# A change to a kernel

A Trainium2 kernel in raw Bass. Each change is traced through the code before it is run; then its result is given, and at the end why.

## The inputs

From the reference program:

~~~python
D_MODEL = 1024
BATCH = 1
SEQ = 512
DEPTH = 2
DEC_BATCH = 8
DEC_SEQ = 1
PAST_LEN = 2048
PAGE_SIZE = 128
N_A_LAYERS = DEPTH // 2
N_B_LAYERS = DEPTH - N_A_LAYERS
HEAD_DIM = 64
D_MEM = D_MODEL // 4
N_MEM_HEADS = D_MEM // HEAD_DIM
N_MEM_TOK = 256
D_RNN = D_MODEL - D_MEM
N_LRU_BLOCKS = D_RNN // HEAD_DIM
LRU_BLOCK = D_RNN // N_LRU_BLOCKS
CONV_W = 4
LRU_C = 8.0
N_HEADS = D_RNN // HEAD_DIM
N_KV_GROUPS = 4
HEADS_PER_GROUP = N_HEADS // N_KV_GROUPS
CMP_LEN = 32
CMP_STRIDE = 16
CMP_HID = 2 * HEAD_DIM
SEL_LEN = 64
N_SEL = 16
WINDOW = 512
N_BUCKETS = 32
MAX_DISTANCE = 1024
N_GROUPS = 4
EXPERTS_PER_GROUP = 8
N_EXPERTS = N_GROUPS * EXPERTS_PER_GROUP
D_EXPERT = 128
TOP_K_IN_GROUP = 2
ALPHA = (2 * DEPTH) ** 0.25
BETA = (8 * DEPTH) ** -0.25
Q_BLOCK = 128
LN_EPS = 1e-5
NEG = -1e30
FORCE = 1e9
SCALE = HEAD_DIM ** -0.5
D_IN_A = 2 * D_RNN + D_MEM
D_IN_B = N_HEADS * HEAD_DIM + 3 * N_HEADS + D_MEM
D_KV_SHARED = 3 * 2 * N_KV_GROUPS * HEAD_DIM
~~~

The reference program's inputs, by name, type and shape:

~~~text
x_prompt: float32 [1, 512, 1024]
x_sample: float32 [8, 1, 1024]
mem_prompt: float32 [1, 256, 1024]
cache_cmp_kv: float32 [160, 128, 2, 4, 64]
cache_slc_kv: float32 [160, 128, 2, 4, 64]
cache_win_kv: float32 [8, 512, 2, 4, 64]
cache_mem_kv: float32 [2, 8, 256, 2, 4, 64]
state_lru_h: float32 [1, 8, 768]
state_conv: float32 [1, 8, 3, 768]
page_table: int32 [8, 16]
w_in_a: float32 [1, 1024, 1792]
conv_w: float32 [1, 4, 768]
conv_b: float32 [1, 768]
w_rg: float32 [1, 12, 64, 64]
b_rg: float32 [1, 768]
w_ig: float32 [1, 12, 64, 64]
b_ig: float32 [1, 768]
lru_lambda: float32 [1, 768]
w_in_b: float32 [1, 1024, 1060]
w_kv_shared: float32 [1024, 1536]
cmp_pe: float32 [2, 32, 64]
cmp_w1: float32 [2, 2048, 128]
cmp_b1: float32 [2, 128]
cmp_w2: float32 [2, 128, 64]
rel_bias: float32 [32, 12]
w_mem_kv: float32 [2, 1024, 512]
w_out: float32 [2, 1024, 1024]
ln1_g: float32 [2, 1024]
ln1_b: float32 [2, 1024]
ln2_g: float32 [2, 1024]
ln2_b: float32 [2, 1024]
w_router_g: float32 [2, 1024, 4]
b_router_g: float32 [2, 4]
w_router_e: float32 [2, 1024, 32]
b_router_e: float32 [2, 32]
w_exp_gate: float32 [2, 32, 1024, 128]
w_exp_up: float32 [2, 32, 1024, 128]
w_exp_down: float32 [2, 32, 128, 1024]
~~~

## The kernel

This version passes the check below. Parts that the changes do not touch are left out, as marked.

~~~python
import math
from contextlib import ExitStack
import numpy as np
import concourse.bass as bass
from concourse import mybir
F32 = mybir.dt.float32
I32 = mybir.dt.int32
ALU = mybir.AluOpType
ACT = mybir.ActivationFunctionType
AX = mybir.AxisListType
P = 128
D = 1024
KT = D // P
T = 512
B = 8
TOK = T + B
HALF = TOK // 2
QT = T // P
# ... lines 19 to 21 left out
GRP = 4
HPG = 3
NH = GRP * HPG
# ... lines 25 to 28 left out
NCP = 31
NREL = NCP + 8 * (QT - 1)
# ... lines 31 to 35 left out
EPG = 8
MEM = 256
ALPHA = 4 ** 0.25
SCALE = 0.125
# ... lines 40 to 42 left out
ROWS = B * NH
# ... lines 44 to 47 left out
C_KV = C_MOE0 + 3 * UNITS
# ... lines 49 to 60 left out
    _n += _w
NPK = _n
# ... lines 63 to 81 stand in the diff
def build(nc, dr):
    ctx = ExitStack()
    with ctx:
        def sb(name, shape, dt=F32):
            return ctx.enter_context(nc.sbuf_tensor("sb_" + name, shape, dt))
        def sem(name):
            return ctx.enter_context(nc.semaphore(name))
        ring = sb("ring", [P, RING, D])
        X = sb("X", [P, KT, TOK])
        R = sb("R", [P, KT, TOK])
        MIX = sb("MIX", [P, KT, TOK])
        compK = sb("compK", [P, B, 2, P])
        compV = sb("compV", [P, B, 256])
        memK = sb("memK", [P, 2, 2, MEM])
        memV = sb("memV", [P, 2, 2, 256])
# ... lines 97 to 99 left out
        ident = sb("ident", [P, P])
# ... lines 101 to 107 left out
        pages = sb("pages", [1, P], I32)
        b1e = sb("b1e", [P, 2])
        slot_i = sb("slot_i", [P, NRT], I32)
# ... lines 111 to 117 stand in the diff
        arena = sb("arena", [P, AR])
        PS = ctx.enter_context(nc.psum_tensor("PS", [P, 8, 512], F32))
        def ar(off, *dims):
            n = int(np.prod(dims))
            assert off + n <= AR, (off, dims)
            v = arena[:, off:off + n]
            if len(dims) == 1:
                return v
            names = "abcde"[:len(dims)]
            pat = f"p ({' '.join(names)}) -> p {' '.join(names)}"
            return v.rearrange(pat, **{names[i]: dims[i] for i in range(1, len(dims))})
        def pcol(name, i, n=1):
            a = PK[name][0] + i
            return pk[:, a:a + n]
# ... lines 132 to 139 left out
        rrow = Mf[0:NH, 2100:2740]
        cmpB = ar(22500, NREL, NH)
# ... lines 142 to 148 left out
        qT = ar(0, 6, TOK)
        mq1 = ar(3120, 2, TOK)
        KT_ = {"slc": ar(4160, 2, TOK), "win": ar(5200, 2, TOK)}
        VT_ = {"slc": ar(6240, 5, 256), "win": ar(7520, 5, 256)}
        kcT = ar(8800, 2, NCP)
        vcp = ar(8864, 256)
        gates = ar(9120, 5, 36)
# ... lines 156 to 171 left out
        vrow_parts = [(0, 0, B, Mf[0:1, 0:2048]), (1, 0, 6, Mf[0:1, 2048:3584]), (1, 6, B, Mf[0:1, 3640:4152])]
        def vrow(i, b):
            for part, b0, b1, v in vrow_parts:
# ... lines 175 to 184 stand in the diff
        sg = [ar(P * i, P) for i in range(2)]
        hidm = [ar(256 + P * i, P) for i in range(2)]
# ... lines 187 to 221 left out
        w1_in = sem("w1_in")
# ... lines 223 to 226 left out
        lin_act = sem("lin_act")
        lin_dve = sem("lin_dve")
        tab_ready = sem("tab_ready")
        tab_moved = sem("tab_moved")
# ... lines 231 to 243 left out
        at_done = sem("at_done")
        u2_done = sem("u2_done")
# ... lines 246 to 260 stand in the diff
        os_turned = sem("os_turned")
        sv_land = [sem("sv_land0"), sem("sv_land1")]
# ... lines 263 to 269 left out
        ds_t, ds_pt, ds_o, ds_out = sem("ds_turned"), sem("ds_moved"), sem("ds_values"), sem("ds_out")
# ... lines 271 to 315 left out
        stores = sem("stores")
        dve_chain = sem("dve_chain")
        def at_least(eng, s, v):
            if not (isinstance(v, int) and v <= 0):
                eng.wait_ge(s, v)
# ... lines 321 to 328 left out
        both = [(0, HALF), (HALF, HALF)]
        tiles5 = [(i * P, P) for i in range(QT)] + [(T, B)]
        def halves(ap):
            return ap.rearrange("p (h t) -> p h t", h=2)
        FILLS = ([("mem", 0)] * 4 + [("mem", 1)] * 4 + [("slck", b) for b in range(B)] +
                 [("wink", 0), ("wink", 4), ("winv", 0), ("winv", 4)] + [("slcv", b) for b in range(B)])
        F_SLCK, F_WINK, F_WINV, F_SLCV = 8, 16, 18, 20
        def fill_landed(eng, f):
# ... lines 337 to 339 left out
            eng.wait_ge(kv_land[f % 2], sum(256 if FILLS[g][0][:3] == "slc" else 16 for g in range(f % 2, f + 1, 2)))
        mem_half = [Rf[:, 2048 * i:2048 * i + 2048].rearrange("p (b x) -> p b x", b=4) for i in range(2)]
        ring4 = ring[:, 0:4, :].rearrange("p s x -> p (s x)")
# ... lines 343 to 385 stand in the diff
            js = range(8 * half, 8 * half + 8)
            pgs = [eng.value_load(pages[0:1, bass.ds(b * PAGES + j, 1)], min_val=0, max_val=NPOOL - 1) for j in js]
            eng.wait_ge(kv_used, max(f - 1, 8) if f < F_SLCV else {0: 8, 1: F_WINV + 1}.get(f - F_SLCV, f - 1))
# ... lines 389 to 397 left out
        def _(sp):
# ... lines 399 to 486 left out
            sp.dma_start(TH, bass.AP(tensor=rows.tensor, offset=rows.offset + 127,
                                     ap=[[NH * 640 - 1, P], [640, NH], [1, T]])).then_inc(th_in, 16)
# ... lines 489 to 491 left out
            sp.wait_ge(os_turned, 1)
            for c in range(C_OUT1, C_MOE1):
                load_chunk(c)
# ... lines 495 to 501 stand in the diff
            pool.dma_start(dr["rd_rows"], dram_rows(dr["rd"].rearrange("(o h) m -> o (h m)", o=1), P)
                           ).then_inc(rd_stored, 16)
            lin_moved(pool, 8)
            pool.dma_start(dr["o_memk"], memK[:]).then_inc(stores, 16)
# ... lines 506 to 511 stand in the diff
            pool.dma_start(dr["o_xr"], xtail[:]).then_inc(stores, 16)
            pool.wait_ge(lru_done, 1)
            pool.dma_start(dr["o_h"], rT[:, :, T - 1:TOK]).then_inc(stores, 16)
# ... lines 515 to 556 left out
        def _(pe):
# ... lines 558 to 654 left out
            def sample_mem(layer):
# ... lines 656 to 673 left out
                for b in range(B):
                    if b % 4 == 0:
                        fill_landed(pe, f + 2 + b // 4)
                    for kt in range(2):
                        for pair in range(2):
                            n = b * 4 + pair * 2
                            mm = pe.matmul(PS[:, 6, n:n + 2],
                                           mem_half[b // 4][:, b % 4, kt * 256 + pair * P:kt * 256 + pair * P + P],
                                           PTM[layer][:, kt, n:n + 2], start=(n == 0 and kt == 0),
# ... lines 683 to 731 stand in the diff
                    for k in range(KT):
# ... lines 733 to 739 left out
            def moe(layer):
# ... lines 741 to 825 left out
                for rt in range(NRT):
# ... lines 827 to 829 left out
                    for k in range(KT):
                        mm = pe.transpose(PS[:, 2 * (rt % 2) + k // 4, (k % 4) * RT:(k % 4) * RT + RT],
                                          rows_tm[rt][0:RT, k * P:k * P + P], ident[0:RT, 0:RT])
                    mm.then_inc(fin_ready, 1)
            pe.wait_ge(gate_sig, 12)
# ... lines 835 to 841 stand in the diff
            norm(0)
# ... lines 843 to 924 left out
            for b in range(B):
# ... lines 926 to 934 left out
                if b % 4 == 3:
# ... lines 936 to 956 stand in the diff
            norm(2)
# ... lines 958 to 960 left out
        def _(act):
            act.dma_start(memT, dr["memT"]).then_inc(mem_in, 16)
            for dst, src in CONSTS:
                act.dma_start(dst, src).then_inc(const_in, 16)
            act.dma_start(w1p, dr["w1p"]).then_inc(w1_in, 16)
# ... lines 966 to 968 left out
            def move(out, in_, scale=1.0):
                return act.activation(out, in_, ACT.Copy, scale=scale)
            for c in range(8):
                bank = unit_ready(c)
# ... lines 973 to 1001 left out
            for c in range(C_INA, C_OUT0):
# ... lines 1003 to 1009 left out
                else:
                    move(halves(mq0[:, n - 12, :]), src, SCALE).then_inc(lin_act, 1)
            for n in range(12):
                act.wait_ge(gmm_done, n + 1)
                b0 = 4 + 2 * (n % 2)
                act.activation(halves((rT, iT)[n // 6][:, n % 6, :]), PS[:, b0:b0 + 2, 0:HALF], ACT.Sigmoid,
                               bias=pcol("brg" if n < 6 else "big", n % 6)).then_inc(gate_sig, 1)
# ... lines 1017 to 1020 left out
            for t in range(RNN):
                act.wait_ge(u2_done, t + 1)
                act.activation(MIX[:, t, :], MIX[:, t, :], ACT.Sqrt, scale=-1.0).then_inc(sq_done, 1)
            def sample_mem(layer):
# ... lines 1025 to 1061 stand in the diff
                    act.activation(MIX[:, :, a:a + m], R[:, :, a:a + m], ACT.Square).then_inc(sqr_ready, 1)
                for hf, (a, m) in enumerate(both):
# ... lines 1064 to 1067 left out
                for k in range(KT):
                    act.activation(X[:, k, :], R[:, k, :], ACT.Identity, bias=pcol(b, 8 * (n // 2) + k),
                                   scale=pcol(g, 8 * (n // 2) + k)).then_inc(x_ready, 1)
# ... lines 1071 to 1112 left out
            for n in range(12):
                bank = unit_ready(C_KV + n)
                br, kv, pair = n // 4, (n // 2) % 2, n % 2
                src = PS[:, bank:bank + 2, 0:HALF]
                if br == 0:
                    move(halves(cmpT[:, kv, pair, :]), src).then_inc(lin_act, 1)
                elif kv == 0:
                    move(halves(KT_[("", "slc", "win")[br]][:, pair, :]), src).then_inc(lin_act, 1)
                else:
                    v = VT_[("", "slc", "win")[br]]
                    move(v[:, 0:QT, pair * P:pair * P + P], PS[:, bank, :].rearrange("p (t x) -> p t x", t=QT))
                    move(v[0:B, QT, pair * P:pair * P + P], PS[0:B, bank + 1, 0:P]).then_inc(lin_act, 1)
# ... lines 1125 to 1131 stand in the diff
            act.activation(gates[0:B, QT, :], PS[0:B, bank + 1, 0:36], ACT.Sigmoid).then_inc(lin_act, 1)
            lin_moved(act, lin_index[C_INB + 8] + 1)
            act.dma_start(dr["gd"], gates[0:B, QT, :]).then_inc(g_stored, 16)
            for kv in range(2):
                act.wait_ge(cp_h, kv + 1)
                act.activation(hgp[:, kv].rearrange("p g c -> p (g c)"), PS[:, 4 + 2 * kv, 0:GRP * NCP],
                               ACT.Gelu_apprx_tanh, bias=b1e[:, kv:kv + 1]).then_inc(cp_g, 1)
            act.wait_ge(g_stored, 16)
            act.dma_start(g96[0:ROWS], dr["gd"].rearrange("b (h x) -> (b h) x", x=3)).then_inc(g96_in, 16)
# ... lines 1141 to 1145 left out
            act.activation(Lc[0:ROWS, 0:NC], Lc[0:ROWS, 0:NC], ACT.Exp, bias=st[0:ROWS, 4:5],
                           accum_out=st[0:ROWS, 5:6]).then_inc(dc_exp, 1)
# ... lines 1148 to 1150 left out
            act.activation(L96[0:ROWS, 0:PAST + 1], L96[0:ROWS, 0:PAST + 1], ACT.Exp, bias=st[0:ROWS, 8:9],
                           accum_out=st[0:ROWS, 9:10]).then_inc(ds_exp, 1)
            act.wait_ge(ds_max, 2)
            act.activation(Lw[0:ROWS, 0:T + 1], Lw[0:ROWS, 0:T + 1], ACT.Exp, bias=st[0:ROWS, 12:13],
                           accum_out=st[0:ROWS, 13:14]).then_inc(ds_exp, 1)
# ... lines 1156 to 1160 left out
        def _(dve):
            chain = [0]
            def link(ins):
                chain[0] += 1
                ins.then_inc(dve_chain, 1)
                dve.wait_ge(dve_chain, chain[0])
            dve.memset(onesD[:], 1.0 / D).then_inc(memset_done, 1)
            dve.memset(tabx[32:33, :], NEG).then_inc(memset_done, 1)
            dve.wait_ge(const_in, 16 * len(CONSTS))
            lam = pcol("lam", 0, 6)
            s = [sp8[:, i, :] for i in range(6)]
# ... lines 1172 to 1188 stand in the diff
            link(dve.tensor_scalar(s[3], s[1], 2.0, None, ALU.add))
            link(dve.reciprocal(s[4], s[3]))
# ... lines 1191 to 1240 left out
            def sample_queries(layer):
                z, q = QZM[layer], (mq0, mq1)[layer]
                link(dve.memset(z, 0.0))
                for h2 in range(2):
                    r0 = 64 * h2
                    for pair in range(2):
                        v = z[r0:r0 + 64].rearrange("p (b x) -> p b x", x=68)
                        ins = dve.tensor_copy(v[:, :, pair * 34 + h2:pair * 34 + h2 + 1],
                                              q[r0:r0 + 64, pair, T:TOK].rearrange("p (b o) -> p b o", o=1))
                return ins
            def sample_mem(layer):
# ... lines 1252 to 1262 left out
                for h2 in range(2):
                    r0 = 64 * h2
# ... lines 1265 to 1315 stand in the diff
                    bank = lin_bank(c0 + m)
                    dve.scalar_tensor_tensor(out=halves(R[:, m, :]), in0=halves(X[:, m, :]), scalar=ALPHA,
                                             in1=PS[:, bank:bank + 2, 0:HALF], op0=ALU.mult, op1=ALU.add
# ... lines 1319 to 1490 left out
            for g2 in range(2):
                for odd in range(2):
                    for kv in range(2):
                        ins = dve.tensor_copy(cmpZ[64 * odd:64 * odd + 64, kv, g2:GRP:2, :],
                                              cmpT[64 * g2:64 * g2 + 64, kv, :, odd:T:2])
            ins.then_inc(z_done, 1)
            dve.wait_ge(cp_o, 1)
            dve.tensor_copy(kcT, PS[:, 4, P:P + 2 * NCP].rearrange("p (a c) -> p a c", a=2)).then_inc(cp_done, 1)
            dve.wait_ge(cp_o, 2)
            dve.tensor_copy(vcp[0:NCP], PS[0:NCP, 5, P:P + 256]).then_inc(cp_done, 1)
            lin_moved(dve, lin_index[C_OUT1])
            link(dve.memset(QZ, 0.0))
            for g2 in range(2):
                r0 = 64 * g2
# ... lines 1505 to 1512 stand in the diff
            dve.wait_ge(dc_s, 1)
            r = slice(0, ROWS)
            s1 = lambda i: st[r, i:i + 1]
            link(dve.tensor_tensor(Lc[r, 0:NC], PS[r, 6, 0:NC], bias96[0:ROWS, 31:31 + 16 * (NC - 1) + 1:16], ALU.add))
            dve.tensor_reduce(s1(4), Lc[r, 0:NC], AX.X, ALU.max, negate=True).then_inc(dc_max, 1)
# ... lines 1518 to 1567 left out
            dve.tensor_copy(OS[0:NH].rearrange("p (a x) -> p a x", a=4), PS[0:NH, 0:4, :]).then_inc(os_moved, 1)
            dve.wait_ge(th_in, 16)
# ... lines 1570 to 1586 stand in the diff
            router(1)
# ... lines 1588 to 1594 left out
def one_hot(dist, rows):
    at = np.where(dist < 0, 32, bucket(dist))
# ... lines 1597 to 1622 left out
    for layer in range(2):
# ... lines 1624 to 1637 left out
    valid = (np.arange(P) >= 31).astype(np.float32)[:, None]
# ... lines 1639 to 1696 left out
    dr = {k: nc.dram_tensor(k, list(v.shape), mybir.dt.from_np(v.dtype), kind="ExternalInput").ap()
          for k, v in dram.items()}
# ... lines 1699 to 1706 left out
    mem = np.stack([np.stack([tokens(o["o_memk"][:, layer]),
                              o["o_memv"][:, layer].transpose(1, 0, 2).reshape(MEM, 256)], axis=1)
                    for layer in range(2)]).reshape(2, 1, MEM, 2, 4, HD)
# ... lines 1710 to 1714 left out
    slc, win = rows
# ... lines 1716 to 1723 left out
~~~

## The check

Each version is built for the chip and then run in the instruction-level simulator with its race detector on. The run must end, and the outputs must be finite and agree with the reference within bounds. A version can fail by a data race, a semaphore race, a deadlock, NaN or inf, wrong values, a read of memory that it has not written, or a refusal by the build. The simulator fills memory that was never written with NaN and refuses most reads of bytes that still belong to an earlier tile.

## Change 1, to the kernel above

~~~diff
--- before.py
+++ after.py
@@ -63,19 +63,32 @@
 ROWC = 2 * NSB + EGRP + EPG
 RK_UP, RK_128, RK_8, RK_T4, RK_T5, RK_TOK = 0, 104, 232, 240, 244, 249
 NRK = RK_TOK + NRT
-def attention_jobs():
-    jobs = [(0, qt, "mem", h) for qt in range(QT) for h in range(4)]
+def attention_duos():
+    duos = [(0, qt, "mem", pair, 0) for qt in range(QT) for pair in range(2)]
     for qt in range(QT):
-        for h in range(NH):
-            jobs += [(1, qt, br, h) for br in ("cmp", "slc", "win")]
-        jobs += [(1, qt, "mem", h) for h in range(4)]
-    return jobs
-JOBS = attention_jobs()
-L_JOBS = [range(0, 16), range(16, len(JOBS))]
-VALUE_JOBS = [16 + 18 * b + 12 for b in range(B)]
+        duos += [(1, qt, "nsa", pair, hh) for pair in range(2) for hh in range(HPG)]
+        duos += [(1, qt, "mem", pair, 0) for pair in range(2)]
+    return duos
+DUOS = attention_duos()
+L_DUOS = [range(0, 8), range(8, len(DUOS))]
+VALUE_DUOS = [8 + 3 + 3 * b for b in range(B)]
+S_ORDER = [{"nsa": ["slc", "win", "cmp"], "mem": ["mem"]}, {"nsa": ["slc", "cmp", "win"], "mem": ["mem"]}]
+E_ORDER = {"nsa": [("slc", 0), ("slc", 1), ("win", 0), ("win", 1), ("cmp", 0), ("cmp", 1)],
+           "mem": [("mem", 0), ("mem", 1)]}
+T_ORDER = {"nsa": [("slc", 0), ("slc", 1), ("win", 0), ("win", 1), ("cmp", 0)], "mem": [("mem", 0), ("mem", 1)]}
+A_ORDER = {"nsa": ["slc", "win", "cmp"], "mem": ["mem"]}
+B_ORDER = {"nsa": ["slc", "win"], "mem": ["mem"]}
+def count_through(order, d, what):
+    return sum(len(order[DUOS[i][2]]) for i in range(d)) + order[DUOS[d][2]].index(what) + 1
+def count_all(order, d):
+    return sum(len(order[DUOS[i][2]]) for i in range(d + 1))
 def bcast(ap, at, n):
     dims = [list(x) for x in ap.ap]
     dims.insert(at + 1, [0, n])
+    return bass.AP(tensor=ap.tensor, offset=ap.offset, ap=dims)
+def spread(ap, at, step, n):
+    dims = [list(x) for x in ap.ap]
+    dims.insert(at + 1, [step, n])
     return bass.AP(tensor=ap.tensor, offset=ap.offset, ap=dims)
 def dram_rows(ap, n):
     return bass.AP(tensor=ap.tensor, offset=ap.offset, ap=[[0, n]] + [list(x) for x in ap.ap][1:])
@@ -111,7 +124,7 @@
         tok_i = sb("tok_i", [P, SLOTS], I32)
         place_i = sb("place_i", [1, SLOTS], I32)
         st = sb("st", [P, 64])
-        jst = sb("jst", [P, 4, 8])
+        jst = sb("jst", [P, 4, 3, 6])
         sp8 = sb("sp8", [P, 6, 6])
         xtail = sb("xtail", [P, RNN, 3 + B])
         AR = 23988
@@ -175,10 +188,14 @@
                 if part == i and b0 <= b < b1:
                     return v[:, (b - b0) * 256:(b - b0) * 256 + 256]
         TH = ar(10800, NH, T)
-        Sb = [ar(16944 + 512 * i, T) for i in range(2)]
-        Pb = [ar(17968 + 512 * i, T) for i in range(2)]
-        PTb = [ar(18992 + 512 * i, T) for i in range(2)]
-        mixTM = [ar(20016 + 1024 * i, D) for i in range(2)]
+        compVf = compV[:, :, :].rearrange("p b x -> p (b x)")
+        compKf = compK[:, :, :, :].rearrange("p b a c -> p (b a c)")
+        P_MEM0 = [ar(16944 + 512 * i, 2, MEM) for i in range(3)]
+        PT_MEM0 = ar(18480, 2, MEM)
+        P_ROWS = [v.rearrange("p (x h k) -> p x h k", x=2, h=2) for v in (ar(16944, 2048), ar(18992, 2048), compVf)]
+        PT_ROWS = compKf.rearrange("p (x h k) -> p x h k", x=2, h=2)
+        P_CMP = [ar(9312 + 64 * i, 2, 32) for i in range(3)]
+        PT_CMP = ar(9504, 2, P)
         QZM = [ar(20272, 544), ar(12432, 544)]
         LM = [ar(21296, MEM), ar(17072, MEM)]
         PTM = [ar(21552, 2, MROWS), ar(17328, 2, MROWS)]
@@ -246,15 +263,15 @@
         sq_done = sem("sq_done")
         lru_done = sem("lru_done")
         bd_in = sem("bd_in")
-        s_done = sem("s_done")
+        s_done = [sem("s_done_low"), sem("s_done_high")]
         max_done = sem("max_done")
         exp_done = sem("exp_done")
+        scaled = sem("scaled")
         pt_ready = sem("pt_ready")
-        pt_done = sem("pt_done")
+        pt_act = sem("pt_act")
+        pt_dve = sem("pt_dve")
         v_done = sem("v_done")
-        o_done = sem("o_done")
-        mt_ready = sem("mt_ready")
-        mt_done = sem("mt_done")
+        o_moved = sem("o_moved")
         kv_land = [sem("kv_land0"), sem("kv_land1")]
         sv_added = sem("sv_added")
         os_moved = sem("os_moved")
@@ -343,43 +360,52 @@
         OS = ring[:, 4:6, :].rearrange("p s x -> p (s x)")
         def kv_buf(f):
             return (ring4, Rf[:, 0:4096])[f % 2] if f >= F_SLCV else (Rf[:, 0:4096], kvb1)[f % 2]
-        def job_tiles(j):
-            layer, qt, br, h = JOBS[j]
-            return {"cmp": 1, "mem": 2}.get(br, qt + 1)
-        def job_nk(j):
-            layer, qt, br, h = JOBS[j]
+        def duo_nk(d, br):
+            layer, qt, kind, pair, hh = DUOS[d]
             return {"cmp": NCP, "mem": MEM}.get(br, (qt + 1) * P)
-        def job_place(j):
-            layer, qt, br, h = JOBS[j]
-            qs = slice(qt * P, qt * P + P)
+        def duo_tiles(d, br):
+            nk = duo_nk(d, br)
+            return [(a, min(P, nk - a)) for a in range(0, nk, P)]
+        def duo_scores(d, br, half):
+            layer, qt, kind, pair, hh = DUOS[d]
+            qs, r0 = slice(qt * P, qt * P + P), 64 * half
             if br == "mem":
-                r0, pair = 64 * (h % 2), h // 2
                 return (mq0, mq1)[layer][r0:r0 + 64, pair, qs], memK[r0:r0 + 64, layer, pair, :]
-            g, hh = divmod(h, HPG)
-            r0, pair = 64 * (g % 2), g // 2
             q = qT[r0:r0 + 64, pair * HPG + hh, qs]
             if br == "cmp":
                 return q, kcT[r0:r0 + 64, pair, :]
-            return q, KT_[br][r0:r0 + 64, pair, 0:job_nk(j)]
-        def job_value(j, kt):
-            layer, qt, br, h = JOBS[j]
-            g = h // HPG
+            return q, KT_[br][r0:r0 + 64, pair, 0:duo_nk(d, br)]
+        def duo_bank(d, br, half):
+            if br == "cmp":
+                return PS[:, 7, 32 * half:32 * half + NCP]
+            return PS[:, {"win": 2}.get(br, 0) + half, 0:duo_nk(d, br)]
+        def duo_probs(d, br, half):
+            if DUOS[d][0] == 0:
+                return P_MEM0[d % 3][:, half, :]
+            if br == "cmp":
+                return P_CMP[d % 3][:, half, 0:NCP]
+            return P_ROWS[d % 3][:, 1 if br == "win" else 0, half, 0:duo_nk(d, br)]
+        def duo_turned(d, br, half):
+            if DUOS[d][0] == 0:
+                return PT_MEM0[:, half, :]
+            if br == "cmp":
+                return PT_CMP[:, half, :]
+            return PT_ROWS[:, 1 if br == "win" else 0, half, :]
+        def duo_value(d, br, half, kt):
+            layer, qt, kind, pair, hh = DUOS[d]
+            a = 128 * pair + 64 * half
             if br == "mem":
-                return memV[:, layer, kt, h * 64:h * 64 + 64]
+                return memV[:, layer, kt, a:a + 64]
             if br == "cmp":
-                return vcp[0:NCP, g * 64:g * 64 + 64]
-            return VT_[br][:, kt, g * 64:g * 64 + 64]
-        def job_column(j):
-            layer, qt, br, h = JOBS[j]
-            if br == "mem":
-                return (0 if layer == 0 else 768) + h * 64
-            g, hh = divmod(h, HPG)
-            return ((g // 2) * HPG + hh) * P + 64 * (g % 2)
-        def last_job(layer, qt):
-            return max(j for j in L_JOBS[layer] if JOBS[j][1] == qt)
-        LASTS = {last_job(layer, qt): (layer, qt) for layer in range(2) for qt in range(QT)}
-        def turns_before(layer, qt):
-            return QT + 2 * qt if layer else qt
+                return vcp[0:NCP, a:a + 64]
+            return VT_[br][:, kt, a:a + 64]
+        def duo_head(d, half):
+            layer, qt, kind, pair, hh = DUOS[d]
+            return (2 * pair + half) * HPG + hh
+        def duo_col(d, br, half):
+            return half if br == "mem" else 3 * half + ("cmp", "slc", "win").index(br)
+        def duo_out(d):
+            return PS[:, 6, 0:128]
         def half_fill(eng, f, half):
             kind, b = FILLS[f]
             buf = kv_buf(f).rearrange("p (j x) -> p j x", j=PAGES)
@@ -495,7 +521,6 @@
             moe_loads(1)
         @block.gpsimd
         def _(pool):
-            pool.dma_start(dr["o_winold"], dr["winnat"][:, 1:, :]).then_inc(stores, 16)
             pool.wait_ge(tab_moved, 1)
             pool.dma_start(dr["rd"], rrow).then_inc(rd_stored, 16)
             pool.wait_ge(rd_stored, 16)
@@ -506,6 +531,8 @@
             pool.dma_start(dr["o_memv"], memV[:]).then_inc(stores, 16)
             pool.wait_ge(const_in, 16 * len(CONSTS))
             pool.dma_start(dr["o_st"], pcol("st", 0, 144)).then_inc(stores, 16)
+            pool.wait_ge(w1_in, 16)
+            pool.dma_start(dr["o_winold"], dr["winnat"][:, 1:, :]).then_inc(stores, 16)
             pool.wait_ge(tab_ready, 4)
             pool.dma_start(wbd, dr["wbd"]).then_inc(bd_in, 16)
             pool.wait_ge(conv_done, RNN)
@@ -683,49 +710,84 @@
                                            stop=(b == 7 and kt == 1), skip_group_check=True)
                     if b % 4 == 3:
                         mm.then_inc(kv_used, 1)
-            def job_s(j):
-                at_least(pe, exp_done, j - 1)
-                q, k = job_place(j)
-                pe.matmul(PS[:, j % 2, 0:job_nk(j)], q, k, start=True, stop=True).then_inc(s_done, 1)
-            def job_t(j):
-                pe.wait_ge(exp_done, j + 1)
-                at_least(pe, pt_done, j - 1)
-                for kt in range(job_tiles(j)):
-                    n = min(P, job_nk(j) - kt * P)
-                    mm = pe.transpose(PS[0:n, 2 + j % 2, kt * P:kt * P + P], Pb[j % 2][:, kt * P:kt * P + n], ident[:])
+            def duo_s(d, br, half):
+                if d >= 1 and DUOS[d - 1][2] == "mem":
+                    pe.wait_ge(exp_done, count_all(E_ORDER, d - 1))
+                elif d >= 1:
+                    held = {"mem": ("slc", half), "cmp": ("cmp", 1)}.get(br, (br, half))
+                    pe.wait_ge(max_done, count_through(E_ORDER, d - 1, held))
+                q, k = duo_scores(d, br, half)
+                if br == "cmp" and half == 0:
+                    pe.wait_ge(s_done[1], count_through(S_ORDER[1], d, "cmp"))
+                pe.matmul(duo_bank(d, br, half), q, k, start=True, stop=True).then_inc(s_done[half], 1)
+            def duo_t(d, br, half):
+                pe.wait_ge(scaled, count_through(E_ORDER, d, (br, half)))
+                if half == 0:
+                    at_least(pe, pt_act, count_through(A_ORDER, d, br) - 1)
+                else:
+                    at_least(pe, pt_dve, count_through(B_ORDER, d, br) - 1)
+                for i, (a, n) in enumerate(duo_tiles(d, br)):
+                    mm = pe.transpose(PS[0:n, 4 + half, a:a + P], duo_probs(d, br, half)[:, a:a + n], ident[:])
+                if br == "cmp":
+                    pe.wait_ge(scaled, count_through(E_ORDER, d, ("cmp", 1)))
+                    mm = pe.transpose(PS[0:NCP, 4, P:2 * P], duo_probs(d, br, 1), ident[:])
                 mm.then_inc(pt_ready, 1)
-            def job_v(j):
-                pe.wait_ge(pt_done, j + 1)
-                at_least(pe, o_done, j - 1)
-                last = job_tiles(j) - 1
-                for kt in range(last + 1):
-                    n = min(P, job_nk(j) - kt * P)
-                    mm = pe.matmul(PS[:, 4 + j % 2, 0:64], PTb[j % 2][0:n, kt * P:kt * P + P], job_value(j, kt),
-                                   start=(kt == 0), stop=(kt == last))
-                mm.then_inc(v_done, 1)
-            def mix_t(layer, qt):
-                pe.wait_ge(o_done, last_job(layer, qt) + 1)
-                for h in range(1 + layer):
-                    at_least(pe, mt_done, turns_before(layer, qt) + h)
-                    for t in range(4 if layer else 2):
-                        mm = pe.transpose(PS[:, 6, t * P:t * P + P],
-                                          mixTM[qt % 2][:, (4 * h + t) * P:(4 * h + t) * P + P], ident[:])
-                    mm.then_inc(mt_ready, 1)
+            def duo_v(d, br, first=False, last=False):
+                pe.wait_ge(pt_act, count_through(A_ORDER, d, br))
+                if br != "cmp":
+                    pe.wait_ge(pt_dve, count_through(B_ORDER, d, br))
+                if first:
+                    at_least(pe, o_moved, d)
+                tiles = duo_tiles(d, br)
+                for kt, (a, n) in enumerate(tiles):
+                    for half in range(2):
+                        r0 = 64 * half
+                        mm = pe.matmul(duo_out(d)[r0:r0 + 64], duo_value(d, br, half, kt),
+                                       duo_turned(d, br, half)[0:n, a:a + P], start=(first and kt == 0),
+                                       stop=(last and kt == len(tiles) - 1))
+                if last:
+                    mm.then_inc(v_done, 1)
+            def duo_step(d, ds, selected_values):
+                old, new = d - 2, d + 1
+                olds = DUOS[old][2] if old in ds else None
+                news = DUOS[new][2] if new in ds else None
+                if olds:
+                    br = "slc" if olds == "nsa" else "mem"
+                    duo_t(old, br, 0)
+                    if selected_values:
+                        at_least(pe, sv_added, sum(v < d for v in VALUE_DUOS))
+                        if d == VALUE_DUOS[-1] + 2:
+                            pe.wait_ge(ds_out, 1)
+                    duo_t(old, br, 1)
+                if news == "mem":
+                    duo_s(new, "mem", 0)
+                    duo_s(new, "mem", 1)
+                elif news:
+                    duo_s(new, "slc", 0)
+                    duo_s(new, "slc", 1)
+                if olds == "nsa":
+                    duo_t(old, "win", 0)
+                    duo_t(old, "win", 1)
+                    duo_v(old, "slc", first=True)
+                elif olds:
+                    duo_v(old, "mem", first=True, last=True)
+                if news == "nsa":
+                    duo_s(new, "win", 0)
+                    duo_s(new, "cmp", 1)
+                    duo_s(new, "win", 1)
+                    duo_s(new, "cmp", 0)
+                if olds == "nsa":
+                    duo_t(old, "cmp", 0)
+                    duo_v(old, "win")
+                    duo_v(old, "cmp", last=True)
+                if selected_values and d in VALUE_DUOS:
+                    selected_values(VALUE_DUOS.index(d))
+                if selected_values and d == VALUE_DUOS[-1] + 1:
+                    turn_samples()
             def prompt_attention(layer, selected_values=None):
-                js = L_JOBS[layer]
-                for j in range(js.start, js.stop + 4):
-                    if selected_values and j in VALUE_JOBS:
-                        selected_values(VALUE_JOBS.index(j))
-                    if selected_values and j == VALUE_JOBS[-1] + 8:
-                        turn_samples()
-                    if j in js:
-                        job_s(j)
-                    if j - 1 in js:
-                        job_t(j - 1)
-                    if j - 2 in js:
-                        job_v(j - 2)
-                    if j - 4 in js and j - 4 in LASTS:
-                        mix_t(*LASTS[j - 4])
+                ds = L_DUOS[layer]
+                for d in range(ds.start - 1, ds.stop + 2):
+                    duo_step(d, ds, selected_values)
             def norm(n):
                 pe.wait_ge(*((acc_done, 2 * NRT * (n // 2 + 1)) if n % 2 else (lin_dve, KT * (n // 2 + 1))))
                 for hf, (a, m) in enumerate(both):
@@ -835,7 +897,7 @@
             sample_mem(0)
             pe.wait_ge(dm_out, 1)
             prompt_attention(0)
-            pe.wait_ge(mt_done, QT)
+            pe.wait_ge(o_moved, L_DUOS[0].stop)
             pe.wait_ge(lru_done, 1)
             for c in range(C_OUT0, C_MOE0):
                 fm_unit(c, MIX, both)
@@ -936,21 +998,20 @@
                     mm.then_inc(kv_used, 1)
             def selected_values(b):
                 fill_landed(pe, F_SLCV + b)
-                at_least(pe, sv_added, b - 1)
                 v = kv_buf(F_SLCV + b).rearrange("p (j x) -> p j x", j=PAGES)
-                out = PS[0:NH, 7, (b % 2) * 256:(b % 2) * 256 + 256]
+                out = PS[0:NH, 5, 0:256]
                 for t in range(PAGES):
                     mm = values(out, PTs[:, t], v[:, t, :], b, start=(t == 0), stop=(t == PAGES - 1))
                 mm.then_inc(kv_used, 1)
             def turn_samples():
                 pe.wait_ge(sv_added, B)
                 for n in range(2 * B):
-                    mm = pe.matmul(PS[:, 7, n * NH:n * NH + NH], OS[0:NH, n * P:n * P + P], ident[0:NH, 0:NH],
+                    mm = pe.matmul(PS[:, 5, n * NH:n * NH + NH], OS[0:NH, n * P:n * P + P], ident[0:NH, 0:NH],
                                    start=True, stop=True)
                 mm.then_inc(os_turned, 1)
             pe.wait_ge(os_moved, 1)
             prompt_attention(1, selected_values)
-            pe.wait_ge(mt_done, 3 * QT)
+            pe.wait_ge(o_moved, L_DUOS[1].stop)
             pe.wait_ge(ds_out, 1)
             for c in range(C_OUT1, C_MOE1):
                 fm_unit(c, MIX, both)
@@ -1025,37 +1086,52 @@
                 act.wait_ge(dm_max, 1 + layer)
                 act.activation(LM[layer][0:MROWS], PS[0:MROWS, 7, 0:MEM], ACT.Exp, bias=st[0:MROWS, 0:1],
                                accum_out=st[0:MROWS, 1:2]).then_inc(dm_exp, 1)
-            def job_exp(j):
-                act.wait_ge(max_done, j + 1)
-                at_least(act, pt_ready, j - 1)
-                nk = job_nk(j)
-                src = PS[:, j % 2, 0:nk] if JOBS[j][2] == "mem" else Sb[j % 2][:, 0:nk]
-                act.activation(Pb[j % 2][:, 0:nk], src, ACT.Exp, bias=jst[:, j % 4, 1:2],
-                               accum_out=jst[:, j % 4, 2:3]).then_inc(exp_done, 1)
-            def job_pt(j):
-                act.wait_ge(pt_ready, j + 1)
-                at_least(act, v_done, j - 1)
-                n, w = min(P, job_nk(j)), P * job_tiles(j)
-                move(PTb[j % 2][0:n, 0:w], PS[0:n, 2 + j % 2, 0:w]).then_inc(pt_done, 1)
-            def mix_move(layer, qt):
-                qs = slice(qt * P, qt * P + P)
-                if layer == 0:
-                    act.wait_ge(mt_ready, qt + 1)
-                    move(MIX[:, 6:8, qs], PS[:, 6, 0:MEM].rearrange("p (t x) -> p t x", t=2)).then_inc(mt_done, 1)
+            def duo_exp(d, br, half):
+                order = E_ORDER[DUOS[d][2]]
+                n = count_through(E_ORDER, d, (br, half))
+                act.wait_ge(max_done, n)
+                c = duo_col(d, br, half)
+                src = duo_bank(d, br, half) if br == "mem" else duo_probs(d, br, half)
+                act.activation(duo_probs(d, br, half), src, ACT.Exp, scale=1.0 if br == "mem" else -1.0,
+                               bias=jst[:, d % 4, 0, c:c + 1], accum_out=jst[:, d % 4, 1, c:c + 1]
+                               ).then_inc(exp_done, 1)
+            def duo_turned_act(d, br):
+                act.wait_ge(pt_ready, count_through(T_ORDER, d, (br, 0)))
+                at_least(act, v_done, d)
+                if br == "cmp":
+                    move(PT_CMP[0:NCP], PS[0:NCP, 4, 0:2 * P].rearrange("p (h q) -> p h q", h=2)).then_inc(pt_act, 1)
                 else:
-                    for i in range(2):
-                        act.wait_ge(mt_ready, turns_before(layer, qt) + i + 1)
-                        move(MIX[:, 4 * i:4 * i + 4, qs], PS[:, 6, :].rearrange("p (t x) -> p t x", t=4)
-                             ).then_inc(mt_done, 1)
+                    nk = duo_nk(d, br)
+                    move(duo_turned(d, br, 0)[:, 0:nk], PS[:, 4, 0:nk]).then_inc(pt_act, 1)
+            def duo_move(d):
+                layer, qt, kind, pair, hh = DUOS[d]
+                act.wait_ge(v_done, d + 1)
+                m = 6 + pair if kind == "mem" else pair * HPG + hh
+                move(MIX[:, m, qt * P:qt * P + P], duo_out(d)).then_inc(o_moved, 1)
             def prompt_attention(layer):
-                js = L_JOBS[layer]
-                for j in range(js.start, js.stop + 4):
-                    if j in js:
-                        job_exp(j)
-                    if j - 1 in js:
-                        job_pt(j - 1)
-                    if j - 4 in js and j - 4 in LASTS:
-                        mix_move(*LASTS[j - 4])
+                ds = L_DUOS[layer]
+                for d in range(ds.start, ds.stop + 3):
+                    kind = DUOS[d][2] if d in ds else None
+                    olds = DUOS[d - 2][2] if d - 2 in ds else None
+                    if kind:
+                        duo_exp(d, *E_ORDER[kind][0])
+                    if d - 3 in ds:
+                        duo_move(d - 3)
+                    if olds:
+                        duo_turned_act(d - 2, A_ORDER[olds][0])
+                    if kind:
+                        duo_exp(d, *E_ORDER[kind][1])
+                    if kind == "nsa":
+                        duo_exp(d, "win", 0)
+                    if olds == "nsa":
+                        duo_turned_act(d - 2, "win")
+                    if kind == "nsa":
+                        duo_exp(d, "win", 1)
+                        duo_exp(d, "cmp", 0)
+                    if olds == "nsa":
+                        duo_turned_act(d - 2, "cmp")
+                    if kind == "nsa":
+                        duo_exp(d, "cmp", 1)
             def norm(n):
                 for hf, (a, m) in enumerate(both):
                     act.wait_ge(xm_ready, 2 * n + hf + 1)
@@ -1125,7 +1201,7 @@
             for n in range(8):
                 bank = unit_ready(C_INB + n)
                 dst = qT[:, n, :] if n < 6 else mq1[:, n - 6, :]
-                move(halves(dst), PS[:, bank:bank + 2, 0:HALF], SCALE).then_inc(lin_act, 1)
+                move(halves(dst), PS[:, bank:bank + 2, 0:HALF], -SCALE if n < 6 else SCALE).then_inc(lin_act, 1)
             bank = unit_ready(C_INB + 8)
             act.activation(gates[:, 0:QT, :], PS[:, bank, :].rearrange("p (t x) -> p t x", t=QT)[:, :, 0:36],
                            ACT.Sigmoid)
@@ -1172,17 +1248,17 @@
             link(dve.tensor_scalar(s[2], lam, -1.0, None, ALU.mult))
             dve.tensor_tensor(s[0], lam, s[2], ALU.max).then_inc(lam_abs, 1)
             dve.wait_ge(tab_ready, 1)
-            dve.tensor_copy(rrow[:, 0:512], PS[0:NH, 4, 0:512])
-            dve.tensor_copy(rrow[:, 512:640], PS[0:NH, 5, 0:128]).then_inc(tab_moved, 1)
+            dve.tensor_scalar(rrow[:, 0:512], PS[0:NH, 4, 0:512], -1.0, None, ALU.mult)
+            dve.tensor_scalar(rrow[:, 512:640], PS[0:NH, 5, 0:128], -1.0, None, ALU.mult).then_inc(tab_moved, 1)
             dve.wait_ge(tab_ready, 2)
             dve.tensor_copy(bias96[0:ROWS, PAST:PAST + 1], PS[0:ROWS, 6, 0:1]).then_inc(tab_moved, 1)
             dve.wait_ge(tab_ready, 3)
             dve.tensor_copy(bias96[0:ROWS, 0:PAST].rearrange("p (a b) -> p a b", a=4), PS[0:ROWS, 0:4, :]
                             ).then_inc(tab_moved, 1)
             dve.wait_ge(tab_ready, 4)
-            dve.tensor_copy(cmpB[:, 0:28].rearrange("p n h -> p (n h)"), PS[:, 0, 0:28 * NH])
-            dve.tensor_copy(cmpB[:, 28:].rearrange("p n h -> p (n h)"), PS[:, 1, 0:(NREL - 28) * NH]
-                            ).then_inc(tab_moved, 1)
+            dve.tensor_scalar(cmpB[:, 0:28].rearrange("p n h -> p (n h)"), PS[:, 0, 0:28 * NH], -1.0, None, ALU.mult)
+            dve.tensor_scalar(cmpB[:, 28:].rearrange("p n h -> p (n h)"), PS[:, 1, 0:(NREL - 28) * NH], -1.0, None,
+                              ALU.mult).then_inc(tab_moved, 1)
             dve.wait_ge(tab_ready, 5)
             dve.tensor_tensor(b1e[:], PS[:, 5, 0:2], pcol("b1", 0, 2), ALU.add).then_inc(tab_moved, 1)
             dve.wait_ge(lam_exp, 1)
@@ -1265,51 +1341,83 @@
                     v = PS[r0:r0 + 64, 6, 0:MROWS].rearrange("p (b a x) -> p a b x", a=2, x=2)
                     ins = dve.tensor_copy(MIX[r0:r0 + 64, 6:8, T:TOK], v[:, :, :, h2])
                 ins.then_inc(dm_out, 1)
-            def job_max(j):
-                layer, qt, br, h = JOBS[j]
-                dve.wait_ge(s_done, j + 1)
-                at_least(dve, exp_done, j - 1)
-                nk, sj = job_nk(j), jst[:, j % 4]
+            def duo_max(d, br, half):
+                layer, qt, kind, pair, hh = DUOS[d]
                 if br == "mem":
-                    dve.tensor_reduce(sj[:, 1:2], PS[:, j % 2, 0:nk], AX.X, ALU.max, negate=True).then_inc(max_done, 1)
+                    if half == 0:
+                        dve.wait_ge(s_done[0], count_through(S_ORDER[0], d, br))
+                        dve.wait_ge(s_done[1], count_through(S_ORDER[1], d, br))
+                        dve.tensor_reduce(jst[:, d % 4, 0, 0:2], PS[:, 0:2, 0:MEM], AX.X, ALU.max, negate=True
+                                          ).then_inc(max_done, 2)
                     return
+                dve.wait_ge(s_done[half], count_through(S_ORDER[half], d, br))
+                if br == "cmp" and half == 1:
+                    dve.wait_ge(s_done[0], count_through(S_ORDER[0], d, br))
+                if d - 3 >= L_DUOS[layer].start:
+                    old = DUOS[d - 3][2]
+                    dve.wait_ge(pt_ready, count_all(T_ORDER, d - 3))
+                nk, h, c = duo_nk(d, br), duo_head(d, half), duo_col(d, br, half)
                 bias = cmpB[:, 8 * (QT - 1 - qt):8 * (QT - 1 - qt) + NCP, h] if br == "cmp" else TH[:, h, T - nk:T]
-                link(dve.tensor_tensor_reduce(out=Sb[j % 2][:, 0:nk], in0=PS[:, j % 2, 0:nk], in1=bias, scale=1.0,
-                                              scalar=-3.0e38, op0=ALU.add, op1=ALU.max, accum_out=sj[:, 0:1]))
-                dve.tensor_scalar(sj[:, 1:2], sj[:, 0:1], -1.0, None, ALU.mult).then_inc(max_done, 1)
-            def job_out(j):
-                layer, qt, br, h = JOBS[j]
-                dve.wait_ge(v_done, j + 1)
-                sj = jst[:, j % 4]
-                link(dve.reciprocal(sj[:, 3:4], sj[:, 2:3]))
-                coef = sj[:, 3:4]
-                if br != "mem":
-                    n = 3 * h + ("cmp", "slc", "win").index(br)
-                    coef = sj[:, 4:5]
-                    if br == "cmp" and qt == 0:
-                        link(dve.tensor_scalar(coef, sj[:, 3:4], gates[:, qt, n:n + 1], pcol("valid", 0),
-                                               ALU.mult, ALU.mult))
-                    else:
-                        link(dve.tensor_scalar(coef, sj[:, 3:4], gates[:, qt, n:n + 1], None, ALU.mult))
-                if j == L_JOBS[layer].start or j - 1 in LASTS:
-                    at_least(dve, mt_ready, turns_before(layer, max(qt - 1, 0)))
-                out = mixTM[qt % 2][:, job_column(j):job_column(j) + 64]
-                o = PS[:, 4 + j % 2, 0:64]
-                if br in ("mem", "cmp"):
-                    dve.tensor_scalar(out, o, coef, None, ALU.mult).then_inc(o_done, 1)
-                else:
-                    dve.wait_ge(o_done, j)
-                    dve.scalar_tensor_tensor(out=out, in0=o, scalar=coef, in1=out, op0=ALU.mult, op1=ALU.add
-                                             ).then_inc(o_done, 1)
-            def prompt_attention(layer, add_values=None):
-                js = L_JOBS[layer]
-                for j in range(js.start, js.stop + 2):
-                    if add_values and j - 2 in VALUE_JOBS:
-                        add_values(VALUE_JOBS.index(j - 2))
-                    if j in js:
-                        job_max(j)
-                    if j - 2 in js:
-                        job_out(j - 2)
+                dve.tensor_tensor_reduce(out=duo_probs(d, br, half), in0=duo_bank(d, br, half), in1=bias, scale=1.0,
+                                         scalar=3.0e38, op0=ALU.add, op1=ALU.min, accum_out=jst[:, d % 4, 0, c:c + 1]
+                                         ).then_inc(max_done, 1)
+            def duo_coef(d):
+                layer, qt, kind, pair, hh = DUOS[d]
+                dve.wait_ge(exp_done, count_all(E_ORDER, d))
+                if kind == "mem":
+                    link(dve.reciprocal(jst[:, d % 4, 2, 0:2], jst[:, d % 4, 1, 0:2]))
+                    return
+                link(dve.reciprocal(jst[:, d % 4, 1, :], jst[:, d % 4, 1, :]))
+                h = duo_head(d, 0)
+                coef = jst[:, d % 4, 2, :].rearrange("p (a b) -> p a b", a=2)
+                link(dve.tensor_tensor(coef, jst[:, d % 4, 1, :].rearrange("p (a b) -> p a b", a=2),
+                                       spread(gates[:, qt, 3 * h:3 * h + 3], 0, 9, 2), ALU.mult))
+                if qt == 0:
+                    link(dve.tensor_scalar(jst[:, d % 4, 2, 0:6:3], jst[:, d % 4, 2, 0:6:3], pcol("valid", 0), None,
+                                           ALU.mult))
+            def duo_scale(d, br, half):
+                c = duo_col(d, br, half)
+                v = duo_probs(d, br, half)
+                dve.tensor_scalar(v, v, jst[:, d % 4, 2, c:c + 1], None, ALU.mult).then_inc(scaled, 1)
+            def duo_turned_dve(d, br):
+                dve.wait_ge(pt_ready, count_through(T_ORDER, d, (br, 1)))
+                at_least(dve, v_done, d)
+                nk = duo_nk(d, br)
+                dve.tensor_copy(duo_turned(d, br, 1)[:, 0:nk], PS[:, 5, 0:nk]).then_inc(pt_dve, 1)
+            def prompt_attention(layer, add_values=None, move_samples=None):
+                ds = L_DUOS[layer]
+                for d in range(ds.start, ds.stop + 2):
+                    kind = DUOS[d][2] if d in ds else None
+                    mids = DUOS[d - 1][2] if d - 1 in ds else None
+                    olds = DUOS[d - 2][2] if d - 2 in ds else None
+                    if add_values and d - 1 in VALUE_DUOS:
+                        add_values(VALUE_DUOS.index(d - 1))
+                    if move_samples and d - 2 == VALUE_DUOS[-1]:
+                        move_samples()
+                    if kind:
+                        duo_max(d, *E_ORDER[kind][0])
+                        duo_max(d, *E_ORDER[kind][1])
+                    if olds:
+                        duo_turned_dve(d - 2, B_ORDER[olds][0])
+                    if mids:
+                        duo_coef(d - 1)
+                        duo_scale(d - 1, *E_ORDER[mids][0])
+                        duo_scale(d - 1, *E_ORDER[mids][1])
+                    if kind == "nsa":
+                        duo_max(d, "win", 0)
+                    if olds == "nsa":
+                        duo_turned_dve(d - 2, "win")
+                    if kind == "nsa":
+                        duo_max(d, "win", 1)
+                    if mids == "nsa":
+                        duo_scale(d - 1, "win", 0)
+                        duo_scale(d - 1, "win", 1)
+                    if kind == "nsa":
+                        duo_max(d, "cmp", 0)
+                        duo_max(d, "cmp", 1)
+                    if mids == "nsa":
+                        duo_scale(d - 1, "cmp", 0)
+                        duo_scale(d - 1, "cmp", 1)
             def out_units(c0):
                 for m in range(KT):
                     dve.wait_ge(w_used, c0 + m + 1)
@@ -1505,8 +1613,9 @@
                 v = QZ[r0:r0 + 64].rearrange("p (b x) -> p b x", x=204)
                 for pair in range(2):
                     a = pair * 102 + g2 * HPG
-                    dve.tensor_copy(v[:, :, a:a + HPG],
-                                    qT[r0:r0 + 64, pair * HPG:pair * HPG + HPG, T:TOK].rearrange("p h b -> p b h"))
+                    dve.tensor_scalar(v[:, :, a:a + HPG],
+                                      qT[r0:r0 + 64, pair * HPG:pair * HPG + HPG, T:TOK].rearrange("p h b -> p b h"),
+                                      -1.0, None, ALU.mult)
             sample_queries(1).then_inc(qz_done, 1)
             dve.wait_ge(stores, 16 * 13)
             sample_mem(1)
@@ -1570,17 +1679,18 @@
             def add_values(b):
                 dve.wait_ge(kv_used, F_SLCV + b + 1)
                 o = OS[0:NH, b * 256:b * 256 + 256]
-                dve.tensor_tensor(o, o, PS[0:NH, 7, (b % 2) * 256:(b % 2) * 256 + 256], ALU.add).then_inc(sv_added, 1)
-            prompt_attention(1, add_values)
-            dve.wait_ge(os_turned, 1)
-            for g2 in range(2):
-                r0 = 64 * g2
-                v = PS[r0:r0 + 64, 7, 0:2 * ROWS].rearrange("p (b a r) -> p a b r", a=2, r=NH)
-                for pair in range(2):
-                    a = pair * 6 + g2 * HPG
-                    ins = dve.tensor_copy(MIX[r0:r0 + 64, pair * HPG:pair * HPG + HPG, T:TOK],
-                                          v[:, pair, :, a:a + HPG].rearrange("p b h -> p h b"))
-            ins.then_inc(ds_out, 1)
+                dve.tensor_tensor(o, o, PS[0:NH, 5, 0:256], ALU.add).then_inc(sv_added, 1)
+            def move_samples():
+                dve.wait_ge(os_turned, 1)
+                for g2 in range(2):
+                    r0 = 64 * g2
+                    v = PS[r0:r0 + 64, 5, 0:2 * ROWS].rearrange("p (b a r) -> p a b r", a=2, r=NH)
+                    for pair in range(2):
+                        a = pair * 6 + g2 * HPG
+                        ins = dve.tensor_copy(MIX[r0:r0 + 64, pair * HPG:pair * HPG + HPG, T:TOK],
+                                              v[:, pair, :, a:a + HPG].rearrange("p b h -> p h b"))
+                ins.then_inc(ds_out, 1)
+            prompt_attention(1, add_values, move_samples)
             out_units(C_OUT1)
             norm(2)
             dve.wait_ge(x_ready, 3 * KT)
~~~

### Trace

1. Hunks in order.
- Schedule: jobs become 40 duos; layer 0 is d=0..7 (mem); layer 1 is d=8..39, per qt six nsa then two mem. `VALUE_DUOS` = 11,14,...,32. Order tables, `spread`.
- `jst` becomes [P,4,3,6].
- Buffers: `P_MEM0` arena 16944..18480, `PT_MEM0` 18480..18992, `P_ROWS` arena 16944..20992+48 and `compV`, `PT_ROWS` in `compK`, `P_CMP` 9312..9504, `PT_CMP` 9504..9760.
- Semaphores: `s_done[0/1]`, `scaled`, `pt_act`, `pt_dve`, `o_moved`.
- Banks: slc/mem scores 0,1; win 2,3; cmp 7; transposes 4,5; output 6.
- Pool: the `o_winold` store moves behind `w1_in`.
- PE `duo_s/t/v/step`; `o_moved` waits; sample values move to bank 5.
- ACT `duo_exp`, `duo_turned_act`, `duo_move`; q scaled by `-SCALE`.
- DVE: negated biases, `duo_max` with min, `duo_coef`, `duo_scale`, `duo_turned_dve`, `QZ` negated, `move_samples`.

2. Counts. `count_through(S_ORDER[0],d,..)` and `S_ORDER[1]` match PE issue: slc0, slc1, win0, cmp1, win1, cmp0 gives low = slc, win, cmp and high = slc, cmp, win. For mem, `max_done` gains 2 at once; the waits are 1 and 2 for d=0, both met by that one increment. Layer 0 ends with `exp_done`=16, `scaled`=16, `o_moved`=8, equal to `L_DUOS[0].stop`.

3. Signs. Scores are -s, `TH` and `cmpB` are -bias, min gives -max, and Exp computes -1·(-(s+b)) + (-max). `QZ` is negated back; `bias96` stays positive. A use of `rd_rows` other than `TH` would lie in lines left out.

4. Layer 0 score banks. `duo_s(1)` waits `exp_done >= 2`, both Exp reads of duo 0, which follow its max. `P_MEM0[d%3]` is rewritten by `duo_exp(d)` with only `max_done`. Does the transpose of d-3 finish first? In PE step d-1, `duo_t(d-3)` is issued before `duo_s(d)`; matmuls complete in program order per the Trainium skill "TensorE: Matmul & The Clock Gate", so `s_done` → `max_done` covers it.

5. Banks 4 and 5. `duo_t(old,br,0)` waits `pt_act >= count-1`, the ACT copy out of bank 4; half 1 waits `pt_dve >= count-1`. For slc after a cmp: A_ORDER counts cmp, B_ORDER does not, and cmp uses bank 4 only. `PT_ROWS` rewrite waits `v_done >= d`, all value matmuls of d-1. Closed by those lines.

6. Bank 6. `duo_v(first)` waits `o_moved >= d`. ACT issues `duo_move(d-3)` before `duo_turned_act(d-2)`, and PE's `v_done` for d-3 comes from the earlier step, so no cycle. Halves write partitions 0..63 and 64..127, separate quadrants, each with `start` on its first matmul; bank 6 sees no other PE writer in the loop.

7. Bank 5 shared with samples. `selected_values(0)` at the end of PE step 11 follows `duo_v(9,"win")`, which waited `pt_dve` for win of 9, the last DVE read of bank 5. DVE adds at step 12. PE step 12 waits `sv_added >= 1` before `duo_t(10,"slc",1)`. Is that so when old is a mem duo? d=17: old=15 is mem, `duo_v(15,"mem")` waits `pt_dve`; d=32: old=30 is mem, the same. `turn_samples` at d=33 follows `duo_v(31,"mem")` and waits `sv_added >= 8`; DVE adds b=7 at step 33. At d=34 PE waits `ds_out` before half 1; DVE calls `move_samples` first in step 34. Ordered. Whether the bank 5 group of `values` conflicts with its own `start` sits in lines left out.

8. Score banks in layer 1. `duo_s(d,"slc",h)` waits `max_done` through (slc,h) of d-1, the DVE read of that bank; Exp reads SBUF. After mem: d=16 waits `exp_done` through 15 for every branch. Banks 2, 3, 7 were last read by duo 13's max, earlier on DVE than max of 15, which precedes exp of 15. Bank 7: cmp1 waits (cmp,1) of d-1. DVE reads cmp0 after `s_done[0]` through cmp, PE's last write there, and cmp1 waits both. cmp0 comes from row tile 0 and waits `s_done[1]` through cmp, which separates the two row tiles in one bank.

9. mem duo after nsa, d=14. PE waits `max_done` through (slc,half) of 13 for banks 0,1. `duo_probs(14,"mem")` is `P_ROWS[2][:,0]`, written by ACT after `max_done`. Last readers: transposes slc of duo 11, issued in PE step 13 before `duo_s(14)`; completion order covers them.

10. `jst` slots. Slot d%4 row 0 is written by max(d), read by exp(d). Max(d) against exp(d-4): `duo_coef(d-4)` waited `exp_done` on DVE earlier. Row 1 is written by ACT's `accum_out` at d, after `max_done`(d), which follows the linked reciprocal and multiply of d-4. Row 2 is rewritten by `duo_coef(d)` after the unlinked reads of `duo_scale(d-4)`, same engine. Is there a wait chain? `scaled`(d-4) → PE transposes → `pt_ready` → `duo_turned_dve(d-4)` waited on DVE at step d-2 for slc and win. For cmp columns, `duo_max(d-1)` waits `pt_ready` count_all(d-4) when d-1 is nsa; when it is mem, `v_done` waits in `duo_turned_dve(d-3)` cover it. The reciprocal over six columns: all six are written by an nsa duo (cols 0..5). Mem uses 0:2 only.

11. Coefficient. `spread(gates[:,qt,3h:3h+3],0,9,2)`: half 1 is head h+3, column +9. `duo_col` order cmp, slc, win matches the old n. `0:6:3` picks both cmp columns. `duo_scale` reads row 2 after a `link`, and reads probs after `exp_done` count_all. Rows below 31 at qt 0 have finite Exp and sum ≥ 1.

12. Deadlock check, steady nsa. DVE step d: max slc(d) needs PE step d-1 scores and `pt_ready` count_all(d-3), given at the end of PE step d-1 by `duo_t(d-3,"cmp",0)`. That needs `scaled` cmp of d-3, issued in DVE step d-2, and `pt_act` win(d-3) from ACT step d-1, which follows exp win0(d-1), needing max win0(d-1) from DVE step d-1. PE step d-1 `duo_s(d,"cmp",1)` needs max cmp1(d-1), DVE step d-1; this needs only `pt_ready` win1(d-3), issued earlier on PE. `duo_coef(d-1)` needs exp cmp1(d-1), after `duo_turned_act(d-3,"cmp")`, satisfied by PE step d-1. No cycle appears.

13. New aliases. `P_ROWS[1]` spans 18992..21040, overlapping `QZM[0]` (20272, layer 0 only). `P_ROWS[0]` overlaps `LM[1]`, `PTM[1]`, as old `Sb` did; `sample_mem(1)` precedes on DVE and PE. `compV`/`compK` are overwritten from d=8; PE attention starts after `os_moved`, whose copy follows the sample matmuls into banks 0..3; their use of `compV` is in lines left out. `P_CMP` begins at 9312, past `gates` ending 9300; tenants of 9312..9760 are in lines left out. The cmp copy reads `PS[0:31,4,0:256]`, both halves written by transposes.

14. Layer 0 start. `duo_t` of duo 0 half 1 has no wait on bank 5; the gate Sigmoids reading banks 4..7 are covered by `pe.wait_ge(gate_sig, 12)`. Value output moves to bank 6, after `dm_out`. MIX[:,6:8] is written by ACT as before.

15. `stores`. Only the position of one store moves; the count 16·13 is unchanged. It now waits `w1_in`, issued unconditionally by ACT.

16. Weighing. No printed line shows a certain fault. The riskiest access is the shared bank 5, closed by `at_least(pe, sv_added, ...)` and `pe.wait_ge(ds_out, 1)`; next are the aliases `compK`, `compV` and arena 9312, which rest on unseen lines, and the two groups in bank 6. A pass is forecast, with a data race the likeliest alternative.

Verdict before the run: it passes the check (chance of passing: 57 in 100).

### Result

The version passed the check. It also gave the right result on a Trainium2 chip.

## Why change 1 passed

A near version failed with a data race:

~~~text
PsumBankConflict: PSUM bank conflict (core 0): PE WRITE(PS) and the earlier Activation READ(PS) both use PSUM bank 6, partitions 0-31, and nothing orders them: the earlier instruction is Activation instruction #112 and engine PE is only synchronized with Activation instructions through #111.
Prior Instruction I-13209 : ACT Activation wait:S[v_done]>=1 out=[dt.float32@sb_MIX_set+3120:[[4160, 128], [1, 128]]] in=[dt.float32@PS_set+3072:[[4096, 128], [1, 128]], 0, 1, 0] func=ActivationFunctionType.Copy  update:S[o_moved]++1
[cut]
~~~

From that version to this one (the hunks that bear on the fault; 14 others are left out):

~~~diff
--- before.py
+++ after.py
@@ -408,5 +406,5 @@
             return half if br == "mem" else 3 * half + ("cmp", "slc", "win").index(br)
         def duo_out(d):
-            return PS[:, 6, 128 * (d % 2):128 * (d % 2) + 128]
+            return PS[:, 6, 0:128]
         def half_fill(eng, f, half):
             kind, b = FILLS[f]
@@ -742,5 +738,5 @@
                     pe.wait_ge(pt_dve, count_through(B_ORDER, d, br))
                 if first:
-                    at_least(pe, o_moved, d - 1)
+                    at_least(pe, o_moved, d)
                 tiles = duo_tiles(d, br)
                 for kt, (a, n) in enumerate(tiles):
@@ -1115,4 +1116,6 @@
                     if kind:
                         duo_exp(d, *E_ORDER[kind][0])
+                    if d - 3 in ds:
+                        duo_move(d - 3)
                     if olds:
                         duo_turned_act(d - 2, A_ORDER[olds][0])
@@ -1130,6 +1133,4 @@
                     if kind == "nsa":
                         duo_exp(d, "cmp", 1)
-                    if d - 3 in ds:
-                        duo_move(d - 3)
             def norm(n):
                 for hf, (a, m) in enumerate(both):
~~~

Bank 6 holds each duo's value output. PE writes it in `duo_v` and ScalarE reads it in `duo_move`. The deciding rule is in the Trainium skill "PSUM — Partial Sum Buffer": two engines on one bank × quadrant collide even at different columns, so the guard goes by bank. The message applies the same rule.

The near version split the bank by columns, `PS[:, 6, 128 * (d % 2):128 * (d % 2) + 128]`, and waited `at_least(pe, o_moved, d - 1)`. I-13209 waits `v_done>=1`, reads `PS_set+3072` (6·512) and writes `sb_MIX_set+3120` (6·520), so it is `duo_move(0)`. The message as cut does not name the PE write. In the printed lines `duo_v` is the only PE writer of bank 6 in the loop, `duo_v(0)` ends before `v_done` reaches 1, and `duo_v(2)` waits `o_moved >= 1`. That leaves `duo_v(1)`, into columns 128 to 255, whose wait value 0 is skipped by `at_least`.

This version waits `at_least(pe, o_moved, d)`, so duo 1 writes only after duo 0's copy has completed, and `duo_out` is one region, `PS[:, 6, 0:128]`. `duo_move(d - 3)` now stands before `duo_turned_act(d - 2, ...)`; it needs `v_done` from the previous PE step, so the tighter wait forms no cycle. The chip run gave the right result; no chip run of the near version is shown.

The trace in hindsight. Step 6 decided it: `o_moved >= d` guards bank 6. Step 16 ranked bank 5 riskiest, while the near version failed in bank 6.

Step 12 is false in "needs only `pt_ready` win1(d-3)": max cmp1(d-1) also waits `s_done[1]`, `s_done[0]` and `pt_ready` count_all(d-4), and follows `duo_coef(d-2)`'s `exp_done` wait. All come from earlier steps, so no cycle results.

Steps 3, 7 and 13 rested on left-out lines: other uses of `rd_rows`, the body of `values`, PE's `sample_mem(1)` call, the last readers of `compK` and `compV`, and the tenants of 9312..9760. The pass settles these for this run, and also the doubt about two groups in bank 6.

To carry over. When a change alternates between column ranges of one PSUM bank and loosens the wait by one trip, check that the PE write still waits for the latest ScalarE or VectorE read of that bank and quadrant, whatever the columns. Evaluate the wait value at the first trips, where it can fall to 0 and be skipped.
